# A change to a kernel

A Trainium2 kernel in Tile. Each change is traced through the code before it is run; then its result is given, and at the end why.

## The inputs

From the reference program:

~~~python
D_MODEL = 2048
BATCH = 1
SEQ = 256
DEPTH = 2
GRID_W = 64
CTX_LEN = 256
EPS = 1e-6
NA_HEADS = 16
NA_HEAD_DIM = 128
NA_WIDTH = NA_HEADS * NA_HEAD_DIM
NA_KH = 8
NA_KW = 16
SSD_HEAD_DIM = 64
SSD_WIDTH = D_MODEL
SSD_HEADS = SSD_WIDTH // SSD_HEAD_DIM
SSD_GROUPS = 8
SSD_HPG = SSD_HEADS // SSD_GROUPS
SSD_STATE = 128
SSD_CONV = 5
SSD_CHUNK = 128
SSD_XBC = SSD_WIDTH + 2 * SSD_GROUPS * SSD_STATE
SC_WIDTH = D_MODEL
SC_CONV = 3
MIX_WIDTH = NA_WIDTH + SSD_WIDTH
COL_Q = 0
COL_GATE_A = COL_Q + NA_WIDTH
COL_Z = COL_GATE_A + NA_WIDTH
COL_K = COL_Z + SSD_WIDTH
COL_V = COL_K + NA_WIDTH
COL_XBC = COL_V + NA_WIDTH
COL_DT = COL_XBC + SSD_XBC
EVEN_IN = COL_DT + 2 * SSD_HEADS
ODD_IN = 4 * SC_WIDTH
N_EVEN = (DEPTH + 1) // 2
N_ODD = DEPTH // 2
kernel_name = 'hybrid_natten_ssd_shortconv_dit'
_drawn_inputs = setup_inputs
def setup_inputs(seed: int = 0) -> dict:
    key = jax.random.key(seed)
    ks = jax.random.split(key, 21)
    nrm = jax.random.normal
    dt0 = jnp.exp(jax.random.uniform(ks[11], (N_EVEN, 2, SSD_HEADS), minval=float(np.log(1e-3)), maxval=float(np.log(1e-1))))
    return {
        'x': nrm(ks[0], (BATCH, SEQ, D_MODEL), jnp.float32),
        'c': nrm(ks[1], (BATCH, D_MODEL), jnp.float32),
        'ctx': nrm(ks[2], (BATCH, CTX_LEN, D_MODEL), jnp.float32),
        'c_ctx': nrm(ks[3], (D_MODEL,), jnp.float32),
        'ada_w': nrm(ks[4], (DEPTH, D_MODEL, 3 * D_MODEL), jnp.float32) * (0.5 * D_MODEL ** -0.5),
        'ada_b': nrm(ks[5], (DEPTH, 3 * D_MODEL), jnp.float32) * 0.02,
        'norm_g': 1.0 + 0.05 * nrm(ks[6], (DEPTH, D_MODEL), jnp.float32),
        'na_ssd_w_in': nrm(ks[7], (N_EVEN, D_MODEL, EVEN_IN), jnp.float32) * D_MODEL ** -0.5,
        'ssd_conv_w': nrm(ks[8], (N_EVEN, SSD_CONV, SSD_XBC), jnp.float32) * SSD_CONV ** -0.5,
        'ssd_conv_b': nrm(ks[9], (N_EVEN, SSD_XBC), jnp.float32) * 0.02,
        'ssd_a_log': jnp.log(jax.random.uniform(ks[10], (N_EVEN, 2, SSD_HEADS), minval=1.0, maxval=16.0)),
        'ssd_dt_bias': dt0 + jnp.log(-jnp.expm1(-dt0)),
        'ssd_d': 1.0 + 0.1 * nrm(ks[12], (N_EVEN, SSD_HEADS), jnp.float32),
        'ssd_norm_g': 1.0 + 0.05 * nrm(ks[13], (N_EVEN, SSD_WIDTH), jnp.float32),
        'q_norm_g': 1.0 + 0.05 * nrm(ks[14], (N_EVEN, NA_HEAD_DIM), jnp.float32),
        'k_norm_g': 1.0 + 0.05 * nrm(ks[15], (N_EVEN, NA_HEAD_DIM), jnp.float32),
        'na_rpb': nrm(ks[16], (N_EVEN, NA_HEADS, 2 * NA_KH - 1, 2 * NA_KW - 1), jnp.float32) * 0.1,
        'na_ssd_w_out': nrm(ks[17], (N_EVEN, MIX_WIDTH, D_MODEL), jnp.float32) * MIX_WIDTH ** -0.5,
        'sc_w_in': nrm(ks[18], (N_ODD, D_MODEL, ODD_IN), jnp.float32) * D_MODEL ** -0.5,
        'sc_conv_w': nrm(ks[19], (N_ODD, SC_CONV, SC_WIDTH), jnp.float32) * SC_CONV ** -0.5,
        'sc_w_out': nrm(ks[20], (N_ODD, SC_WIDTH, D_MODEL), jnp.float32) * SC_WIDTH ** -0.5,
    }
def setup_inputs(seed=0):
    import zlib
    import numpy as np
    out = dict(_drawn_inputs(seed))
    spreads = {}
    factors = {'ctx': 3.036,
     'ssd_conv_b': 8.0,
     'ssd_d': 7.602,
     'ssd_norm_g': 4.706,
     'q_norm_g': 8.0,
     'k_norm_g': 8.0,
     'na_rpb': 64.0}
    for name, (base, spread) in spreads.items():
        noise = np.random.default_rng([zlib.crc32(name.encode()), seed]).standard_normal(out[name].shape)
        drawn = base * np.exp(spread * noise) if base else spread * noise
        out[name] = jnp.asarray(drawn.astype(out[name].dtype))
    for name, factor in factors.items():
        out[name] = (out[name] * factor).astype(out[name].dtype)
    return out
~~~

## The kernel

This version passes the check below. Parts that the changes do not touch are left out, as marked.

~~~python
from collections import defaultdict, deque
from contextlib import ExitStack
import concourse.bass as bass
import concourse.tile as tile
from concourse import mybir
from concourse._compat import with_exitstack
F32 = mybir.dt.float32
F32R = mybir.dt.float32r
AF = mybir.ActivationFunctionType
ALU = mybir.AluOpType
AX = mybir.AxisListType
D = 2048
# ... lines 13 to 29 left out
class Plan:
# ... lines 31 to 47 left out
    def ready(self, aps):
        return max((self.w[k] for a in aps for k in self.keys(a)), default=0.0)
# ... lines 50 to 55 left out
    def cost(self, e, op, i, ins, outs):
        n = max(self.size(a) for a in ins + outs)
        if e == "PE":
            n, cols = self.size(outs[0]), outs[0].ap[0][1]
# ... lines 60 to 120 left out
def kernel_body(ctx: ExitStack, tc, x, cx, ada0, w0, adaT, w_in, w_out, sc_in, sc_out, rpb, small, const,
# ... lines 122 to 128 left out
    V, S, G, T, DMA = nc.vector, nc.scalar, nc.gpsimd, nc.tensor, nc.sync
    DMA2 = nc.scalar
    plan = Plan()
    E = plan.add
    def st(shape, tag, dt=F32, name=None):
        return sb.tile(list(shape), dt, tag=tag, name=name or tag, bufs=1)
    def drt(shape, name):
        return dr.tile(list(shape), F32, name="dram_" + name)
    GEM = (range(0, 16), range(16, 48), range(48, 64))
    NTMP, NHALF, NRAW, NW = 9, 8, 5, 3
    free_t = [st([128, 512], f"tmp{k}") for k in range(NTMP)]
    free_h = [st([128, 256], f"half{k}") for k in range(NHALF)]
    free_b = [pj.tile([128, 512], F32, tag=f"bank{k}", name=f"bank{k}", bufs=1) for k in range(8)]
# ... lines 142 to 161 left out
    two = lambda ap: ap.rearrange("p (a b) -> p a b", a=2)
    four = lambda ap: ap.rearrange("p (a b) -> p a b", a=4)
    def mm(o, l, r, start, stop):
        E(T.matmul(o, l, r, start=start, stop=stop, skip_group_check=True))
# ... lines 166 to 291 left out
    def give(pool, *bs):
        pool.extend(bs)
    W_ = lambda eng, *aps, nb=0: (eng, aps, nb)
    when = lambda f: ("if", f, 0)
# ... lines 296 to 300 left out
    C_ = lambda n: cs_[:, _coff[n][0]:_coff[n][1]]
    ident, strip, mask, mid, mhalf = C_("ident"), C_("strip"), C_("mask"), C_("mid"), C_("mhalf")
# ... lines 303 to 305 left out
    RAW, HL = {}, {}
# ... lines 307 to 311 left out
    def issue():
        while (loads or later) and (free_r or (loads and callable(loads[0]))):
# ... lines 314 to 316 left out
            if later and (not loads or (ngem[0] < loads[0][7] and len(RAW) - ngem[0] >= 5 - loads[0][7])):
                kind, key, w, r0, nb, c0, n = later.popleft()
                ngem[0] += 1
            elif loads:
                kind, key, w, r0, nb, c0, n, _ = loads.popleft()
# ... lines 322 to 363 left out
        E(V.tensor_tensor(out=Lo, in0=v, in1=H.bitcast(F32), op=ALU.subtract))
# ... lines 365 to 420 left out
    def q_proj(w, c0, nc_, rows=D):
        room[0] = 2 if w is w_in and c0 >= COL_K else 1
        nb = 1024 // nc_
        for r0 in range(0, rows, nb * 128):
# ... lines 425 to 442 left out
    E(V.scalar_tensor_tensor(out=cth, in0=cth, scalar=1.0, in1=sm[:, 0:32], op0=ALU.add, op1=ALU.mult))
    csil = st([128, 32], "csil")
    E(V.tensor_scalar(out=csil, in0=cth, scalar1=0.5, scalar2=None, op0=ALU.mult))
# ... lines 446 to 482 left out
    for r0 in (0, 1024):
# ... lines 484 to 502 left out
        E(V.tensor_scalar(out=o, in0=s, scalar1=1.0 / n, scalar2=eps, op0=ALU.mult, op1=ALU.add))
        E(G.tensor_tensor(out=o, in0=o, in1=mhalf[:, :w], op=ALU.pow))
    XS = {}
    ssq = st([128, 16], "ssq")
    def x_load(t):
        src = x if t < 2 else cx
        r0 = (t % 2) * 128
# ... lines 510 to 517 left out
    E(V.tensor_scalar(out=bs1, in0=P_("ab0")[:, 16:32], scalar1=1.0, scalar2=None, op0=ALU.add))
# ... lines 519 to 533 left out
        E(V.tensor_reduce(out=rx[:, t:t + 1], in_=ssq[:, 4 * t:4 * t + 4], axis=AX.X, op=ALU.add))
# ... lines 535 to 544 left out
        ps = bank()
# ... lines 546 to 573 left out
    def mm_ws(ps, actH, actL, H, Lo, n, first, last):
        for b in range(H.shape[-1] // 128):
# ... lines 576 to 581 left out
            mm(o, H[:, bb], actL[:, :n], False, False)
            mm(o, Lo[:, bb], actH[:, :n], False, last)
            if n == 512 or b % 2:
                pump()
    def chunk(kb0, kind, ps, first, last, lhs=None):
# ... lines 587 to 598 left out
    def proj(nc_, kind, ps, nxt, leave=False):
# ... lines 600 to 611 left out
    def ada_gen():
        bc = lambda ap: ap.unsqueeze(2).to_broadcast([128, 2, 2])
        for j in range(8):
            k2 = slice(2 * j, 2 * j + 2)
            for part, dst in ((0, A0), (1, S0)):
                if part and j in DOTS:
                    yield when(lambda: ("S", j) in got)
                    continue
                ps = None
                for q in range(4):
                    key = ("ada", j, part, q)
                    w_ = 2 if j == 0 else 4
                    if q % w_ == 0:
                        ks = [("ada", j, part, q + i) for i in range(w_)]
                        yield when(lambda: all(k in RAW for k in ks))
                        yield W_("PE", *[RAW[k][1] for k in ks], nb=0 if ps is not None else 1)
                    if ps is None:
                        ps = bank()
                    raw, v = RAW.pop(key)
                    for g in range(4):
                        mm(ps[32 * g:32 * g + 32, :256], cpad[:, 4 * q + g, :], v[:, g, :], q == 0, q == 3)
# ... lines 633 to 637 left out
                yield W_("PE", Rt)
# ... lines 639 to 643 left out
                E(V.tensor_reduce(out=p2, in_=ps[:, 256:].rearrange("p (b g c) -> p b c g", b=2, c=32)[:, :, 0:2, :],
                                  axis=AX.X, op=ALU.add))
# ... lines 646 to 651 left out
            for ts in ((0, 1), (2,), (3,)) if j == 0 else ((0, 1, 2, 3),):
                yield when(lambda: all(("xm", t, j) in got for t in ts))
                spans = [(k, slice(max(256 * k, 128 * ts[0]), min(256 * k + 256, 128 * ts[-1] + 128)))
                         for k in range(2) if {2 * k, 2 * k + 1} & set(ts)]
                o = slice(128 * ts[0], 128 * ts[-1] + 128)
                for kb in (2 * j, 2 * j + 1):
                    if j:
                        yield when(lambda: need[0] >= j or plan.t["DVE"] <= plan.t["PE"] + 600)
# ... lines 660 to 679 left out
                    give(free_t, hf)
# ... lines 681 to 693 left out
    def part_gen(j, key, t, o, p):
        yield when(lambda: j == 0 or ("part", j - 1, key, t) in got)
# ... lines 696 to 702 left out
    mrow, crow = drt([2, D], "mrow"), drt([2, D], "crow")
# ... lines 704 to 708 left out
    def rows_out(col, dst, n=16):
        yield W_("PE", col, nb=1)
        ps = bank()
# ... lines 712 to 716 left out
        E(DMA2.dma_start(dst, rowt[:n, :]))
    in_rows = lambda r: r.rearrange("(b c) -> b c", c=128)
    def dot_gen():
        yield when(lambda: "crow" in got and all(("xm", t, 7) in got for t in (2, 3)) and need[0] >= 2)
        full = []
        for c in range(2):
            yield W_("SP", crow)
            full.append(st([128, D], ("KT", "KL")[c], name=f"full{c}"))
            E(DMA.dma_start(full[c], crow[c].partition_broadcast(128)))
        part_ = statk.rearrange("p (b c h) -> p b c h", b=4, c=2)
        for j in DOTS:
            for q in range(4):
                yield when(lambda: ("dot", j, q) in RAW)
                raw = RAW["dot", j, q][0]
                yield when(lambda: need[0] >= j or plan.ready([raw]) + 2000 <= plan.t["DVE"])
# ... lines 732 to 736 left out
                RAW.pop(("dot", j, q))
                give_raw(raw)
                issue()
            k2 = slice(2 * j, 2 * j + 2)
            yield W_("DVE", statk)
            S_ = S0[:, k2, :]
# ... lines 743 to 748 stand in the diff
        yield when(lambda: ("S", DOTS[-1]) in got)
        for q, blocks in enumerate(GEM):
            for h in range(2):
# ... lines 752 to 761 stand in the diff
                    issue()
            yield W_("DVE", gp)
            p2 = lambda lo, n: (gp[:, 0, lo:lo + n], gp[:, 1, lo:lo + n])
            if q == 1:
                a, b = p2(16, 32)
                o = M1.rearrange("p r b -> p (r b)")
# ... lines 768 to 782 left out
    def rows_(j, key, t, ps, HLo, first, last):
        for k in range(2):
            kb = 2 * j + k
            tt = slice(t * 128, (t + 1) * 128)
            mm(ps, hH[kb][:, tt], HLo[0][:, k], first and k == 0, False)
            mm(ps, hL[kb][:, tt], HLo[0][:, k], False, False)
            mm(ps, hH[kb][:, tt], HLo[1][:, k], False, last and k == 1)
# ... lines 790 to 792 left out
        ps, = banks(1)
# ... lines 794 to 800 left out
    for j in range(8):
        need[0] = j
        if j == 1:
            plan.RATE = 360.0
        force(lambda: ("h", j, 0 if j == 0 else 3) in got, (urgent,) if j == 0 else (urgent, side))
        if j == 0:
# ... lines 807 to 809 left out
            for k in range(2):
                for i, (a_, w_) in enumerate(((hH, 0), (hL, 0), (hH, 1))):
                    for t in range(2):
                        mm(psk[t], a_[k][:, t * 128:(t + 1) * 128], w3[0][w_][:, k], k == 0 and i == 0, k == 1 and i == 2)
# ... lines 814 to 843 left out
    plan.RATE = Plan.RATE
    KT, KL = st([128, 4, 512], "KT", F32R), st([128, 4, 512], "KL", F32R)
    cwh = st([128, 160], "cwh")
    E(V.tensor_scalar(out=cwh, in0=P_("cw"), scalar1=0.5, scalar2=None, op0=ALU.mult))
    cbh = st([128, 32], "cbh")
    E(V.tensor_scalar(out=cbh, in0=P_("cb"), scalar1=0.5, scalar2=None, op0=ALU.mult))
    st([128, 48], "scwh")
    gqk = st([128, 1], "gqk")
    E(V.scalar_tensor_tensor(out=gqk, in0=P_("qg"), scalar=float(128 ** -0.5), in1=P_("kg"), op0=ALU.mult, op1=ALU.mult))
    vd = drt([256, 512], "vd")
    for b_ in bias:
        E(G.memset(b_.rearrange("p a b -> p (a b)")[:, 128:544], 0.0))
    dcol = P_("dcol")
    mixd = drt([32, 128, 256], "mixd")
    mH = [None] * 32
    def put_mix(i, o):
        if free_rows[0] > i % 16:
            yield W_("ACT", o)
            hl = st([128, 2, 256], f"hH{i}" if i < 16 else f"hL{i - 16}", F32R, name=f"mix{i}")
            E(S.copy(hl[:, 0], o))
            yield W_("DVE", hl[:, 0])
            E(V.tensor_tensor(out=hl[:, 1], in0=o, in1=hl[:, 0].bitcast(F32), op=ALU.subtract))
            mH[i] = hl
# ... lines 867 to 869 left out
        E(DMA2.dma_start(mixd[i], o))
# ... lines 871 to 874 left out
    def turn_v(t):
        for r in range(2):
            yield W_("SP", Vt[:, t, :])
            E(DMA.dma_start(vd.rearrange("(c r) n -> c r n", r=4)[:, 2 * t + r, :], Vt[64 * r:64 * r + 64, t, :]))
    def turned_v(a):
        yield W_("SP", vd)
        E(DMA.dma_start(Vt[:, 0:2, :], vd.rearrange("(t p) n -> p t n", p=128)))
# ... lines 882 to 886 left out
    def kq_gen(key, a, ps, nt, stat, dst, low, banked):
        for t in range(nt):
# ... lines 889 to 893 left out
            give(free_t, jk)
# ... lines 895 to 906 left out
        yield when(lambda: not (attn[0] < 8 * (a if key else 0)))
        for hp in (0, 2):
            yield W_("PE", kns[0], kns[1], nb=1)
# ... lines 910 to 915 left out
            hh = slice(hp, hp + 2)
            if key == "K":
                if hp:
                    give(free_t, kns[0], kns[1])
                i = pt.rearrange("p (h k c) -> p h k c", h=2, k=2)
                dh_, dl_ = (x_[:, hh, :].rearrange("p h (k c) -> p h k c", k=4)[:, :, 0::3, :] for x_ in (dst, low))
                E(S.copy(dh_, i))
                yield W_("DVE", dst[:, hh, :])
                E(V.tensor_tensor(out=dl_, in0=i, in1=dh_.bitcast(F32), op=ALU.subtract))
            else:
                if hp:
                    give(free_t, kns[0], kns[1])
                i, dh_, dl_ = pt, dst[:, hh, :].rearrange("p h c -> p (h c)"), low[:, hh, :].rearrange("p h c -> p (h c)")
                E(S.mul(dh_, i, gqk))
                yield W_("DVE", dst[:, hh, :])
                E(V.scalar_tensor_tensor(out=dl_, in0=i, scalar=gqk, in1=dh_.bitcast(F32), op0=ALU.mult, op1=ALU.subtract))
            give(free_b, pt)
        for t in range(2, nt):
            yield W_("PE", kns[t], nb=1)
# ... lines 935 to 937 left out
            o = slice(t * 128 - 128, t * 128)
            yield W_("ACT", pt)
            give(free_t, kns[t])
# ... lines 941 to 945 left out
    def v_gen(a, ps):
        yield when(lambda: not (attn[0] < 8 * a))
# ... lines 948 to 956 left out
    def silu2_gen(key, a, ps, dst, ok):
        yield when(lambda: ok())
        for b in range(2):
# ... lines 960 to 965 left out
            give(free_t, th)
            give(free_b, ps[b])
        got.add((key, a))
    BLOCKS = ((1, 2, slice(0, 256)), (2, 3, slice(0, 256)), (0, 0, slice(0, 160)), (3, 1, slice(96, 256)))
    PHL, VHL = [], [st([128, 4, 128], f"V{k}", F32R) for k in "HL"]
    s4s = [st([128, 8], f"s4_{k}") for k in range(4)]
    def head_gen(a, h):
        hd = 4 * a + h
# ... lines 974 to 984 stand in the diff
        sps = {}
        span = lambda qt: slice(96 * qt, 96 * qt + 416)
        def score(qt):
            ps = bank()
            o = slice(qt * 128, (qt + 1) * 128)
            k_ = span(qt)
            mm(ps[:, :416], QT[:, h, o], KT[:, h, k_], True, False)
            mm(ps[:, :416], QT[:, h, o], KL[:, h, k_], False, False)
            mm(ps[:, :416], QL[:, h, o], KT[:, h, k_], False, True)
            return ps
        def top(qt, ps):
# ... lines 996 to 1002 stand in the diff
            give(free_b, ps)
            E(V.tensor_scalar(out=s4[:, 2 + qt:3 + qt], in0=s4[:, qt:qt + 1], scalar1=-1.0, scalar2=None, op0=ALU.mult))
            yield W_("ACT", sp, s4)
            E(S.activation(sc, sc, AF.Exp, bias=s4[:, 2 + qt:3 + qt], scale=1.0, accum_out=s4[:, 4 + qt:5 + qt]))
        def scale_(qt):
            sp = sps[qt]
            E(V.reciprocal(s4[:, 6 + qt:7 + qt], s4[:, 4 + qt:5 + qt]))
            parts = ((sp[:, 0:416], sp[:, 0:416]),) if qt == 0 else ((sps[0][:, 480:512], sp[:, 96:128]),
                                                                      (sp[:, 128:512], sp[:, 128:512]))
            for o_, i_ in parts:
                E(V.tensor_scalar(out=o_, in0=i_, scalar1=s4[:, 6 + qt:7 + qt], scalar2=0.5, op0=ALU.mult, op1=ALU.mult))
        def trans(qt):
            pt = bank()
            for kt in range(3 if qt == 0 else 4):
                i_ = sps[0][:, 384:512] if qt and kt == 0 else sps[qt][:, kt * 128:(kt + 1) * 128]
                turn(pt[:, kt * 128:(kt + 1) * 128], i_)
            if qt:
                give(free_t, *[sps[k] for k in range(2)])
            return pt
        def parts_(ap, qt):
            f = ap.rearrange("p a b -> p (a b)")
            if qt == 0:
                return [(ap[:, 0:3, 0:128], slice(0, 384), 3)]
            edge = bass.AP(tensor=f.tensor, offset=f[:, 128:].offset, ap=[f.ap[0], [736, 2], [1, 32]])
            return [(ap[:, 1:4, 128:256], slice(128, 512), 3), (edge, None, 2)]
        def of(pt, sl, n):
            if sl is None:
                return bass.AP(tensor=pt.tensor, offset=pt.offset, ap=[pt.ap[0], [96, 2], [1, 32]])
            return pt[:, sl].rearrange("p (a b) -> p a b", a=n)
        yield when(lambda: ("K", a) in got and ("Q", a) in got)
        yield ("grow", 2, 0)
        yield W_("PE", KL[:, h, :], QL[:, h, :], nb=1)
# ... lines 1035 to 1037 left out
        yield W_("PE", nb=1)
# ... lines 1039 to 1045 left out
        yield when(lambda: hd < 1 or ("pv", hd - 1) in got)
# ... lines 1047 to 1050 left out
        for qt in range(2):
            yield W_("PE", sps[qt], nb=1)
            pt = trans(qt)
            yield W_("ACT", pt)
            hs_, ls_ = parts_(PH, qt), parts_(PL, qt)
            for o_, sl, n in hs_:
                E(S.copy(o_, of(pt, sl, n)))
            yield W_("DVE", *[o_ for o_, _, _ in hs_])
            for (o_, sl, n), (l_, _, _) in zip(hs_, ls_):
                E(V.tensor_tensor(out=l_, in0=of(pt, sl, n), in1=o_.bitcast(F32), op=ALU.subtract))
            give(free_b, pt)
        yield ("cap", 0, 0)
        yield when(lambda: ("V", a) in got and ("G", a) in got)
# ... lines 1064 to 1069 left out
        E(V.tensor_tensor(out=VL, in0=vh, in1=VH.bitcast(F32), op=ALU.subtract))
        yield W_("PE", PL, VL, nb=1)
        po = bank()
        for i, (kt, vt, q_) in enumerate(BLOCKS):
            mm(two(po)[:, :, q_], VH[:, vt], PHL_[:, :, kt, q_], i == 0, False)
            mm(po[:, q_], VL[:, vt], PH[:, kt, q_], False, i == 3)
        got.add(("pv", hd))
# ... lines 1077 to 1080 left out
        E(S.copy(rows4(o), cols4(po[:, 256:])))
        yield W_("DVE", o)
        E(V.tensor_tensor(out=rows4(o), in0=cols4(po[:, :256]), in1=rows4(o), op=ALU.add))
        give(free_b, po)
        E(V.tensor_tensor(out=o, in0=o, in1=gt[:, h, :], op=ALU.mult))
        attn[0] += 2
# ... lines 1087 to 1093 stand in the diff
        tt, rw = tmp(), half()
        E(DMA.dma_start(rw[:, :128], rows[0].partition_broadcast(128)))
        yield W_("ACT", ps)
        E(S.copy(tt, ps))
        give(free_b, ps)
        yield W_("PE", tt, nb=1)
# ... lines 1100 to 1110 left out
        E(V.tensor_tensor(out=v4, in0=p4[:, :, :64], in1=v4, op=ALU.add))
        give(free_b, pt)
        E(V.tensor_tensor(out=v4, in0=v4, in1=per(rw[:, :64]), op=ALU.add))
        yield W_("ACT", vm)
        E(S.activation(rw[:, 64:128], rw[:, 64:128], AF.Exp))
        E(S.activation(e, vf, AF.Abs))
        E(S.activation(e, e, AF.Exp, scale=-1.0))
        yield W_("DVE", tt)
        E(V.tensor_scalar(out=s, in0=e, scalar1=2.0, scalar2=None, op0=ALU.add))
        E(V.reciprocal(s, s))
        yield W_("DVE", tt)
        E(V.tensor_tensor(out=s, in0=s, in1=e, op=ALU.mult))
        E(V.tensor_tensor(out=s2, in0=s, in1=s, op=ALU.mult))
        E(V.tensor_scalar(out=e, in0=s2, scalar1=1.0 / 17, scalar2=None, op0=ALU.mult))
# ... lines 1125 to 1128 left out
        E(V.scalar_tensor_tensor(out=e, in0=e, scalar=1.0, in1=s, op0=ALU.add, op1=ALU.mult))
        E(V.tensor_scalar(out=vf, in0=vf, scalar1=0.0, scalar2=None, op0=ALU.max))
        E(V.scalar_tensor_tensor(out=vf, in0=e, scalar=2.0, in1=vf, op0=ALU.mult, op1=ALU.add))
        E(V.scalar_tensor_tensor(out=four(s2m), in0=v4, scalar=-1.0, in1=per(rw[:, 64:128]), op0=ALU.mult, op1=ALU.mult))
        dtm, dam, ha, hm = v4, four(s2m), s2m, vm
        E(V.tensor_copy(dtl, dtm[:, 0:2, :]))
        sS = rw
        yield W_("SP", s2m)
        E(DMA.dma_start(two(sS), strict))
        yield W_("PE", ha, sS, nb=1)
        pb = bank()
        pc = pb.rearrange("p (t c) -> p t c", t=8)
        sS2 = two(sS)
        mm(pc[:, 0:2, f], U, dam[:, 0:2, f], True, True)
        mm(pc[:, 0:2, b], L, dam[:, 0:2, b], False, True)
        for i, d_, lo in ((0, f, 0), (1, b, 1)):
            mm(pc[:, 2, d_], sS2[:, i, :], dam[:, lo, d_], False, True)
        t0 = plan.t["PE"]
        yield when(lambda: plan.t["PE"] > t0 + 2500)
        for i, d_ in ((0, f), (1, b)):
            mm(pc[:, 4:6, d_], sS2[:, i, :], dam[:, 2:4, d_], False, True)
        for d_, o, q in ((f, slice(3, 5), slice(0, 4, 3)), (b, slice(3, 6, 2), slice(1, 3))):
            mm(pc[:, o, d_], ONES, dam[:, q, d_], False, True)
        yield W_("DVE", pb)
        E(V.tensor_copy(csl, pc[:, 0:2, :]))
        E(V.tensor_scalar(out=ncs, in0=csl, scalar1=-1.0, scalar2=None, op0=ALU.mult))
# ... lines 1155 to 1158 left out
        E(V.tensor_tensor(out=wl[:, f], in0=wl[:, f], in1=dtm[:, 0, f], op=ALU.mult))
        E(V.tensor_tensor(out=wl[:, b], in0=wl[:, b], in1=dtm[:, 1, b], op=ALU.mult))
        E(V.tensor_tensor(out=wst, in0=wst, in1=dtm[:, 2:4, :], op=ALU.mult))
        give(free_h, hm, ha, sS)
        yield W_("PE", csl, nb=1)
        pr = bank()
        for t in range(2):
            turn(pr[:64, t * 128:(t + 1) * 128], csl[:, t, :])
        rw = tt
        yield W_("DVE", pr)
        E(V.tensor_copy(rw[:64, 0:256], pr[:64, :256]))
        yield W_("ACT", rw[:64, 0:256])
# ... lines 1171 to 1178 stand in the diff
        p3 = ps.rearrange("p (s t) -> p s t", s=nseg)
        yield W_("ACT", ps)
        E(S.activation(acc_, p3, AF.Identity, bias=cbh[:, ch:ch + 1], scale=cwh[:, 64 + ch:64 + ch + 1]))
        for k in (0, 1, 3, 4):
            yield W_("DVE", acc_)
            s = k - 2
# ... lines 1185 to 1192 left out
        E(V.scalar_tensor_tensor(out=o, in0=th, scalar=1.0, in1=acc_, op0=ALU.add, op1=ALU.mult))
    ssd_done = [0]
    Btm = [None]
    def make_b(s, ps):
        bts = []
        for i in range(2):
            bt, th = tmp(), tmp()
            b3, t3 = two(bt), two(th)
            yield from conv(ps[i], 16 + 2 * s + i, 2, b3, t3)
            if i == 0:
                yield when(lambda: not (ssd_done[0] < 2 * s))
# ... lines 1204 to 1206 left out
            give(free_t, th)
            bts.append(bt)
        for i in range(2):
            b3 = two(bts[i])
            yield W_("PE", bts[i], nb=1)
# ... lines 1212 to 1219 left out
            give(free_t, bts[i])
        got.add(("B", s))
    def make_c(s, ps):
        yield when(lambda: not (ssd_done[0] < 2 * s))
# ... lines 1224 to 1231 left out
    def make_x(s, gi, ps):
        xf = []
        for b in range(2):
            xt, th = tmp(), tmp()
            yield from conv(ps[b], 4 * s + 2 * gi + b, 2, two(xt), two(th))
            give(free_b, ps[b])
            conv_end(two(xt), two(th), two(xt))
            give(free_t, th)
            xf.append(xt)
        yield ("cap", 2, 0)
        yield when(lambda: ("B", s) in got and ("C", s) in got and "dt" in got and ssd_done[0] >= 2 * s)
        yield ("grow", 5, 0)
        if True:
            g = 2 * s + gi
            xw, xwl = [tmp(), tmp()], tmp()
            for b in range(2):
                i = 2 * gi + b
                yield W_("PE", xf[b], nb=1)
# ... lines 1250 to 1257 left out
                sub = lambda q: two(q)[:, :, b * 128:(b + 1) * 128].rearrange("p d (h c) -> p d h c", h=2)
# ... lines 1259 to 1265 left out
            yield W_("PE", xw[0], xw[1], nb=1)
            ph = bank()
            for t in range(2):
                mm(ph, Btm[0][:, gi, t, :], xw[t], t == 0, t == 1)
            give(free_t, *xw)
# ... lines 1271 to 1274 left out
            yield W_("PE", xwl, nb=1)
            p1 = bank()
            for d_ in range(2):
                mm(p1[:, d_ * 256:(d_ + 1) * 256], Btm[0][:, gi, 2 + d_, :], xwl[:, d_ * 256:(d_ + 1) * 256], d_ == 0, True)
            give(free_t, xwl)
            h1t = tmp()
            yield W_("DVE", p1, h0t)
            for d_ in range(2):
                E(V.tensor_tensor(out=h1t[:, d_ * 256:(d_ + 1) * 256].rearrange("p (h c) -> p h c", h=4),
                                  in0=h0t[:, d_ * 256:(d_ + 1) * 256].rearrange("p (h c) -> p h c", h=4),
                                  in1=ebc[:, d_ * 32 + 4 * g:d_ * 32 + 4 * g + 4].unsqueeze(2).to_broadcast([128, 4, 64]),
                                  op=ALU.mult))
            E(V.tensor_tensor(out=h1t, in0=p1, in1=h1t, op=ALU.add))
            give(free_b, p1)
            for b in range(2):
                i = 2 * gi + b
# ... lines 1291 to 1299 stand in the diff
                    for c in range(2):
                        hs = h0t if c == d_ else h1t
                        mm(pin[:, d_ * 256 + c * 128:d_ * 256 + (c + 1) * 128], hs[:, d_ * 256 + b * 128:d_ * 256 + (b + 1) * 128],
                           Cl[:, gi, c * 128:(c + 1) * 128], d_ == 0 and c == 0, True)
                yield W_("DVE", pin, Et)
                E(V.tensor_tensor(out=Et, in0=pin, in1=Et, op=ALU.mult))
                give(free_b, pin)
                yield W_("DVE", Et)
                E(V.scalar_tensor_tensor(out=yi[:, i, :], in0=xf[b][:, 0:256], scalar=dcol[:, 4 * s + i:4 * s + i + 1],
                                         in1=Et[:, 0:256], op0=ALU.mult, op1=ALU.add))
                E(V.tensor_tensor(out=yi[:, i, :], in0=yi[:, i, :], in1=Et[:, 256:512], op=ALU.add))
                give(free_t, Et, xf[b])
            give(free_t, h0t, h1t)
        got.add(("X", s, gi))
    def group_gen(s, gi):
        g = 2 * s + gi
        yield when(lambda: all(k in got for k in (("X", s, 0), ("X", s, 1), ("Z", s))))
        yield W_("PE", Bl, Cl, nb=1)
        pcb = bank()
        for c in range(2):
            cc = slice(c * 128, (c + 1) * 128)
            mm(pcb[:, cc], Bl[:, gi, cc], Cl[:, gi, cc], c == 0, True)
        CB = tmp()
        yield W_("DVE", pcb)
        bc = lambda ap: ap.unsqueeze(1).to_broadcast([128, 2, 128])
        for k, m in ((0, U), (1, L)):
            E(V.tensor_tensor(out=two(CB[:, k * 256:(k + 1) * 256]), in0=two(pcb[:, :256]), in1=bc(m), op=ALU.mult))
        give(free_b, pcb)
        ys, sqs, Ds, both_rows = [], [], [], []
        for b in range(2):
            yield W_("SP", csr)
# ... lines 1331 to 1338 stand in the diff
                rw = rows[hh]
                Dm, M = rw[:, 0:256], rw[:, 256:512]
                yield W_("ACT", rw)
                for c in range(2):
                    cc = slice(c * 128, (c + 1) * 128)
                    E(S.activation(M[:, cc], M[:, cc], AF.Identity, bias=ncs[:, c, 32 + h:33 + h], scale=1.0))
                yield W_("DVE", M)
                for c in range(2):
                    cc = slice(c * 128, (c + 1) * 128)
# ... lines 1348 to 1351 left out
                for c in range(2):
                    cc = slice(c * 128, (c + 1) * 128)
# ... lines 1354 to 1356 left out
                for c in range(2):
                    cc = slice(c * 128, (c + 1) * 128)
# ... lines 1359 to 1361 left out
                o = rows[0][:, hh * 256:hh * 256 + 256]
                E(V.tensor_tensor(out=o, in0=Dm, in1=M, op=ALU.mult))
                Ds.append(o)
            give(free_t, rows[1])
            if b:
                give(free_t, CB)
            both_rows.append(rows[0])
        yield W_("PE", Ds[3], nb=1)
        py = bank()
        for b in range(2):
            for c in range(2):
                for hh in range(2):
                    c0 = (2 * gi + b) * 128 + hh * 64
                    mm(py[64 * hh:64 * hh + 64, b * 256 + c * 128:b * 256 + (c + 1) * 128], xtm[:, c, c0:c0 + 64],
                       Ds[2 * b + hh][:, c * 128:(c + 1) * 128], b == 0 and c == 0, True)
        give(free_t, *both_rows)
# ... lines 1378 to 1391 left out
        E(V.tensor_tensor(out=sqs[0], in0=sqs[0], in1=sqs[1], op=ALU.add))
        give(free_h, sqs[1])
        yield ("cap", 0, 3)
        yield W_("PE", sqs[0], nb=1)
        pst = bank()
        for t in range(2):
            mm(pst[:, t:t + 1], sqs[0][:, t * 128:(t + 1) * 128], ONES[:, :1], t == 0, True)
# ... lines 1399 to 1402 left out
        E(V.tensor_scalar(out=r2, in0=pst[:, 0:2], scalar1=1.0 / 256, scalar2=4 * EPS, op0=ALU.mult, op1=ALU.add))
        give(free_b, pst)
        E(G.tensor_tensor(out=r2, in0=r2, in1=mhalf[:, :2], op=ALU.pow))
        yield W_("PE", r2, nb=1)
# ... lines 1407 to 1423 left out
    def do_g(a, nxt, leave=False):
        psG = banks(2)
        proj(512, 256, psG, nxt, leave)
        spawn(urgent, silu2_gen("G", a, psG, gt, lambda: attn[0] >= 8 * a and (a or ("K", 0) in got)), 1)
# ... lines 1428 to 1449 left out
    for k in range(2):
        W, _ = use()
        for kb in range(8 * k, 8 * k + 8):
            mm(psD, W[:, kb - 8 * k], hH[kb], kb == 0, False)
            mm(psD, W[:, kb - 8 * k], hL[kb], False, kb == KB - 1)
# ... lines 1455 to 1486 left out
    def mix_gen(ip):
        pair = (2 * ip, 2 * ip + 1)
        yield when(lambda: all(i in written or mH[i] is not None for i in pair) and free_rows[0] > (2 * ip + 1) % 16)
# ... lines 1490 to 1495 left out
        m3 = two(mx)
        E(DMA2.dma_start(m3[:, :n], mixd[i0:i0 + n].rearrange("b p c -> p b c")))
        yield W_("ACT", mx)
        for j, i in enumerate(pair):
            hl = st([128, 2, 256], f"hH{i}" if i < 16 else f"hL{i - 16}", F32R, name=f"mix{i}")
# ... lines 1501 to 1513 left out
    x1 = []
    passed = set()
    at = [0]
    def res_gen(k, c0, ps):
        cols = slice(c0, c0 + 512)
# ... lines 1519 to 1521 left out
        for t in range(2):
            yield when(lambda: at[0] >= 9 + 3 * t or k in passed)
            gb, xr = tmp(), tmp()
# ... lines 1525 to 1527 left out
        for t in range(2):
            gb, xr = g2[t]
# ... lines 1530 to 1556 left out
        E(V.scalar_tensor_tensor(out=A1, in0=M1[:, 1], scalar=1.0, in1=P_("g1"), op0=ALU.add, op1=ALU.mult))
# ... lines 1558 to 1580 left out
        E(V.tensor_reduce(out=s3, in_=ss1[:, :, 0:3], axis=AX.X, op=ALU.add))
        E(V.tensor_scalar(out=s3, in0=s3, scalar1=D * EPS, scalar2=None, op0=ALU.add))
# ... lines 1583 to 1691 left out
    for ns in ((0, 512), (1024,), (1536,)):
        pss = [banks(2) for n in ns]
        for ip in range(16):
# ... lines 1695 to 1702 left out
            if hold[0]:
# ... lines 1704 to 1709 left out
                if free_w and pos["split"] in RAW:
                    split()
                spawn(urgent, norm_gen(), 0, 1)
                for t in range(2):
                    done_ = 0
                    for q, (H, Lo) in enumerate(ws):
                        for b in range(2):
                            i = 2 * order[NTAIL + q] + b
                            tt = slice(t * 128, (t + 1) * 128)
                            for a_, w_ in ((0, H), (0, Lo), (1, H)):
                                if t and done_ == NSTOP:
                                    force(lambda: ("r", 0) in got, (urgent,))
                                mm(pss[0][t], mH[i][:, a_, tt], w_[:, b], False, NTAIL + q == 15 and b == 1 and a_ == 1)
# ... lines 1723 to 1731 left out
        if len(ns) == 2:
            force(lambda: attn[0] == 32 and not side)
            x1 += [st([128, D], "KT", name="x1a"), st([128, D], "Vt", name="x1b")]
# ... lines 1735 to 1751 left out
    ud = [drt([258, 512], f"u{i}") for i in range(4)]
# ... lines 1753 to 1755 left out
    def ordered(k, gen):
        yield when(lambda: seq[0] == k)
# ... lines 1758 to 1760 left out
        if k == 13:
            budget[0] += 4
            give(free_t, *cg, *u)
        seq[0] += 1
    def over(rows_, b):
        yield W_("PE", *rows_, nb=1)
# ... lines 1767 to 1778 left out
    def hv_gen(i, ps):
# ... lines 1780 to 1787 left out
        if i == 0:
            E(V.memset(wr[0][:2], 0.0))
            yield W_("SP", wr[0])
            for d in ud:
                z = d[0:1, :]
                E(DMA.dma_start(bass.AP(tensor=z.tensor, offset=z.offset, ap=[[257 * 512, 2], [1, 512]]), wr[0][:2]))
        yield W_("SP", *u, *wr)
        for t in range(2):
            E(DMA.dma_start(ud[i][1 + 128 * t:129 + 128 * t, :], u[t]))
        for k in range(3):
            E(DMA.dma_start(wr[k], scr[k, i * 512:(i + 1) * 512].partition_broadcast(128)))
        for t in range(2):
            yield W_("SP", *cg, ud[i])
            for k in range(2):
                E(DMA.dma_start(cg[k], ud[i][128 * t + 2 * k:128 * t + 2 * k + 128, :]))
# ... lines 1803 to 1808 left out
        give(free_t, *wr)
# ... lines 1810 to 1816 left out
    def bg_gen(i, ps):
# ... lines 1818 to 1822 left out
        for b in range(0, 4, 2):
            pt = yield from over(sg, b)
            for k in range(2):
                kb, p_ = 4 * i + b + k, pt[:, k * 256:k * 256 + 256]
                yield W_("ACT", pt)
                hl = st([128, 2, 256], f"hH{kb}", F32R, name=f"y2_{kb}")
                E(S.copy(hl[:, 0], p_))
                yield W_("DVE", hl[:, 0])
                E(V.tensor_tensor(out=hl[:, 1], in0=p_, in1=hl[:, 0].bitcast(F32), op=ALU.subtract))
                y2[kb] = hl
            give(free_b, pt)
    for i in range(4):
        for part, gen in ((1, cg_gen), (2, hv_gen), (3, gg_gen), (0, bg_gen)):
            ps = banks(2)
            kb0 = 0
            if i == 0 and part == 1:
                kb0 = 8
                ws = []
                for t in range(2):
                    for kb in range(8):
# ... lines 1843 to 1846 left out
                        tt = slice(t * 128, (t + 1) * 128)
                        for a_, w_ in ((0, H), (0, Lo), (1, H)):
                            mm(ps[t], h1[kb][a_][:, tt], w_[:, kb % 2], kb == 0 and a_ == 0 and w_ is H, False)
# ... lines 1850 to 1853 left out
                force(lambda: ("h1", kb + 1, 1) in got)
                chunk(kb, "act", ps, kb == 0, kb == KB - 2, lambda i: h1[i])
            spawn(urgent, ordered(4 * i + (1, 2, 3, 0).index(part), gen(i, ps)), 2 if i == 0 and part in (1, 2) else 0)
    def fin_gen(n, ps):
        cols = slice(n * 512, (n + 1) * 512)
        yield when(lambda: n_back[0] >= 15)
# ... lines 1860 to 1876 stand in the diff
            force(lambda: n_back[0] >= 15, (urgent, back))
        ps = banks(2)
        for kb in range(0, KB if n < 3 else KB - 6, 2):
            force(lambda: y2[kb + 1] is not None)
# ... lines 1881 to 1894 stand in the diff
def kernel(**inputs):
    import numpy as np
    import concourse.bacc as bacc
    from concourse.bass_utils import run_bass_kernel_spmd
    f = lambda n: np.asarray(inputs[n])
    chan = lambda v: np.asarray(v).reshape(-1, 128).T
    def col(v):
        o = np.zeros((128, 1), np.float32)
        o[:v.size, 0] = v.ravel()
        return o
    small = np.concatenate([
        chan(f('c')), chan(f('c_ctx')), chan(f('norm_g')[0]), chan(f('ada_b')[0]), chan(f('norm_g')[1]), chan(f('ada_b')[1]),
        chan(f('ssd_conv_w')[0]), chan(f('ssd_conv_b')[0]), chan(f('ssd_norm_g')[0]), col(f('q_norm_g')), col(f('k_norm_g')),
        chan(f('sc_conv_w')[0]), col(f('ssd_dt_bias')), col(f('ssd_a_log')),
        chan(np.repeat(f('ssd_d')[0], 64))], axis=1)
    j = np.arange(128)
    qc, kc = j // 4 + 32 * np.arange(2)[:, None], np.arange(64)
    start = np.clip(qc - 8, 0, 48)[:, :, None]
    ok = np.where((kc >= start) & (kc < start + 16), 0, -1e30).astype(np.float32)
# ... lines 1914 to 1920 stand in the diff
    const = np.concatenate([
        np.eye(128, dtype=np.float32), one((j[:, None] % 32) == np.arange(2)[None]), np.full((128, 16), -0.5, np.float32),
        ok[0, :, 32:40], ok[1, :, 24:32], le, o, le.T, ok[0, :, :32], ok[1, :, 32:]], axis=1)
    strict = np.stack([lt.T, lt], axis=1)
    ada0 = np.stack([f('ada_w')[0][q * 512:(q + 1) * 512, b + j * 256:b + j * 256 + 256].reshape(4, 128, 256).transpose(1, 0, 2)
                     for j in range(8) for b in (2048, 0) for q in range(4)]).reshape(64, 128, 1024)
    w0 = np.stack([f('na_ssd_w_in')[0][j * 256:j * 256 + 256, c:c + 512].reshape(2, 128, 512).transpose(1, 0, 2)
                   for j in range(8) for c in (COL_K, COL_V, COL_Q)]).reshape(24, 128, 1024)
    for j in (4, 5, 7):
        for q in range(4):
            k0, c0 = (q % 2) * 1024, j * 256 + (q // 2) * 128
            ada0[8 * j + 4 + q] = f('ada_w')[0][k0:k0 + 1024, c0:c0 + 128].T
    adaT = np.concatenate([f('ada_w')[0][:, 4096:], f('ada_w')[1]], axis=1).reshape(2, 1024, 64, 128).transpose(2, 0, 3, 1)
    adaT = adaT.reshape(128, 128, 1024)
    arr = {
        'x': f('x')[0], 'cx': f('ctx')[0], 'ada0': ada0, 'w0': w0, 'adaT': adaT, 'w_in': f('na_ssd_w_in')[0],
        'w_out': f('na_ssd_w_out')[0], 'sc_in': f('sc_w_in')[0], 'sc_out': f('sc_w_out')[0], 'rpb': table,
        'small': small, 'const': const, 'strict': strict,
        'rows': np.concatenate([f('ssd_dt_bias')[0].reshape(1, 64), f('ssd_a_log')[0].reshape(1, 64)], axis=1),
# ... lines 1940 to 1942 left out
    for n in _INS:
        a = np.ascontiguousarray(arr[n])
# ... lines 1945 to 1950 left out
    return r.results[0]["out_0"].reshape(1, 256, D)
~~~

## The check

Each version is built for the chip and then run in the instruction-level simulator with its race detector on. The run must end, and the outputs must be finite and agree with the reference within bounds. A version can fail by a data race, a semaphore race, a deadlock, NaN or inf, wrong values, a read of memory that it has not written, or a refusal by the build. The simulator fills memory that was never written with NaN and refuses most reads of bytes that still belong to an earlier tile. Tile gives a tile its slot at its first write; tiles of one tag take their slots in the order in which the code first writes them, while other ready work may be reordered; a deadlock over slots is found when the kernel is built.

## Change 1, to the kernel above

~~~diff
--- before.py
+++ after.py
@@ -743,6 +743,7 @@
             E(V.tensor_reduce(out=S_, in_=part_[:, 0:2], axis=AX.X, op=ALU.add))
             E(V.tensor_tensor(out=S_, in0=S_, in1=P_("ab0")[:, k2].unsqueeze(2).to_broadcast([128, 2, 2]), op=ALU.add))
             got.add(("S", j))
+    n_dot = [0]
     def gemv_gen():
         yield from rows_out(csil, crow.rearrange("r (b c) -> (r b) c", c=128), 32)
         got.add("crow")
@@ -752,10 +753,11 @@
                 yield W_("SP", crow, csb)
                 E(DMA.dma_start(csb, crow[0, h * 1024:(h + 1) * 1024].partition_broadcast(128)))
                 for m in blocks:
-                    yield when(lambda: ("gem", m, h) in RAW and plan.ready([RAW["gem", m, h][0]]) + 1500 <= plan.t["DVE"])
+                    yield when(lambda: ("gem", m, h) in RAW and (n_dot[0] < plan.t["PE"] / 9600.0 - 22 or plan.ready([RAW["gem", m, h][0]]) + 1500 <= plan.t["DVE"]))
                     yield W_("DVE", RAW["gem", m, h][0], csb)
                     raw, _ = RAW.pop(("gem", m, h))
                     ngem[0] -= 1
+                    n_dot[0] += 1
                     E(V.tensor_tensor_reduce(out=raw, in0=raw, in1=csb, scale=1.0, scalar=0.0, op0=ALU.mult, op1=ALU.add,
                                              accum_out=gp[:, h, m:m + 1]))
                     give_raw(raw)
@@ -974,11 +976,10 @@
         bt, s4 = bias[hd % 2], s4s[hd % 4]
         yield when(lambda: hd < 2 or ("pv", hd - 2) in got)
         yield W_("SP")
-        bf = bt.rearrange("p a b -> p (a b)")[:, :672]
-        for o_, c_, n_ in ((0, 0, 128), (304, 128, 64), (544, 192, 128)):
-            E(DMA.dma_start(bf[:, o_:o_ + n_], rpb[hd, :, c_:c_ + n_]))
+        bf = bt.rearrange("p a b -> p (a b)")[:, :736]
+        E(DMA.dma_start(bass.AP(tensor=bf.tensor, offset=bf.offset, ap=[bf.ap[0], [304, 3], [1, 128]]), rpb[hd]))
         yield W_("DVE", bt)
-        for o_, m_ in ((0, mask[:, 0:32]), (304, mid), (544, mask[:, 32:64])):
+        for o_, m_ in ((0, mask[:, 0:32]), (304, mid), (608, mask[:, 32:64])):
             n_ = m_.shape[-1]
             bv = bf[:, o_:o_ + 4 * n_].rearrange("p (c r) -> p c r", r=4)
             E(V.tensor_tensor(out=bv, in0=bv, in1=m_.unsqueeze(2).to_broadcast([128, n_, 4]), op=ALU.add))
@@ -996,7 +997,7 @@
             sp = sps[qt] = tmp()
             if qt == 0:
                 E(V.memset(sp[:, 416:480], 0.0))
-            b_ = bass.AP(tensor=bf.tensor, offset=bf[:, 336 * qt:].offset, ap=[bf.ap[0], [128, 2], [1, 208]])
+            b_ = bass.AP(tensor=bf.tensor, offset=bf[:, 336 * qt:].offset, ap=[bf.ap[0], [128 + 64 * qt, 2], [1, 208]])
             sc = sp[:, span(qt)]
             E(V.tensor_tensor_reduce(out=two(sc), in0=two(ps[:, :416]), in1=b_, scale=1.0,
                                      scalar=-3.0e38, op0=ALU.add, op1=ALU.max, accum_out=s4[:, qt:qt + 1]))
@@ -1087,7 +1088,7 @@
         yield from put_mix(hd, o)
     dtl, csl, wst, wl = st([128, 2, 64], "dtl"), st([128, 2, 64], "csl"), st([128, 2, 64], "wst"), st([128, 64], "wl")
     ncs, ebc = st([128, 2, 64], "ncs"), st([128, 64], "ebc")
-    csr, exr = drt([64, 256], "csr"), drt([64, 256], "exr")
+    csr, exr = drt([32, 2, 256], "csr"), drt([32, 2, 256], "exr")
     def dt_gen(ps):
         f, b = slice(0, 32), slice(32, 64)
         per = lambda ap: ap.unsqueeze(1).to_broadcast([128, 4, 64])
@@ -1171,8 +1172,10 @@
         E(S.activation(rw[:64, 256:512], pr[:64, :256], AF.Exp))
         give(free_b, pr)
         yield W_("AQ", rw)
-        E(DMA2.dma_start(csr, rw[:64, 0:256]))
-        E(DMA2.dma_start(exr, rw[:64, 256:512]))
+        for d_ in range(2):
+            E(DMA2.dma_start(csr[:, d_, :], rw[32 * d_:32 * d_ + 32, 0:256]))
+        for d_ in range(2):
+            E(DMA2.dma_start(exr[:, d_, :], rw[32 * d_:32 * d_ + 32, 256:512]))
         give(free_t, rw)
         got.add("dt")
     def conv(ps, ch, nseg, acc_, th):
@@ -1291,9 +1294,8 @@
                 yield W_("SP", exr)
                 Et = tmp()
                 for hh in range(2):
-                    e0 = exr[4 * g + 2 * b + hh, :]
-                    E(DMA.dma_start(two(Et)[64 * hh:64 * hh + 64],
-                                    bass.AP(tensor=e0.tensor, offset=e0.offset, ap=[[0, 64], [32 * 256, 2], [1, 256]])))
+                    e0 = exr[4 * g + 2 * b + hh]
+                    E(DMA.dma_start(Et[64 * hh:64 * hh + 64], e0.rearrange("d t -> (d t)").partition_broadcast(64)))
                 yield W_("PE", h1t, nb=1)
                 pin = bank()
                 for d_ in range(2):
@@ -1331,8 +1333,8 @@
             rows = []
             for hh in range(2):
                 rw = tmp()
-                r0 = csr[4 * g + 2 * b + hh, :]
-                E(DMA.dma_start(two(rw), bass.AP(tensor=r0.tensor, offset=r0.offset, ap=[[0, 128], [32 * 256, 2], [1, 256]])))
+                r0 = csr[4 * g + 2 * b + hh]
+                E(DMA.dma_start(rw, r0.rearrange("d t -> (d t)").partition_broadcast(128)))
                 rows.append(rw)
             for hh in range(2):
                 h = 4 * g + 2 * b + hh
@@ -1860,17 +1862,20 @@
         gb, o = tmp(), tmp()
         yield W_("SP", mrow[1:2])
         E(DMA.dma_start(gb, mrow[1, cols].partition_broadcast(128)))
-        for t in range(2):
-            if t:
+        for t, c0, c1 in ((0, 0, 512), (1, 0, 512)) if n < 3 else ((0, 0, 512), (1, 0, 256), (1, 256, 512)):
+            if t and not c0:
                 o = tmp()
-            yield when(lambda: n < 3 or (3, t) in at)
-            yield W_("DVE", ps[t], gb)
-            E(V.tensor_tensor(out=o, in0=ps[t], in1=gb, op=ALU.mult))
-            give(free_b, ps[t])
-            E(V.tensor_tensor(out=o, in0=o, in1=x1[t][:, cols], op=ALU.add))
-            yield W_("SP", o)
-            E(DMA.dma_start(out[t * 128:(t + 1) * 128, cols], o))
-            give(free_t, o)
+            c = slice(c0, c1)
+            yield when(lambda: n < 3 or (3, t, c1) in at)
+            yield W_("DVE", ps[t][:, c], gb)
+            E(V.tensor_tensor(out=o[:, c], in0=ps[t][:, c], in1=gb[:, c], op=ALU.mult))
+            if c1 == 512:
+                give(free_b, ps[t])
+            E(V.tensor_tensor(out=o[:, c], in0=o[:, c], in1=x1[t][:, n * 512 + c0:n * 512 + c1], op=ALU.add))
+            yield W_("SP", o[:, c])
+            E(DMA.dma_start(out[t * 128:(t + 1) * 128, n * 512 + c0:n * 512 + c1], o[:, c]))
+            if c1 == 512:
+                give(free_t, o)
         give(free_t, gb)
     for n in range(4):
         if n == 1:
@@ -1881,14 +1886,14 @@
             chunk(kb, "act", ps, kb == 0, kb == KB - 2, lambda i: (y2[i][:, 0], y2[i][:, 1]))
         spawn(urgent, fin_gen(n, ps), 3)
     ws = [use(q) for q in range(3)]
-    for t in range(2):
+    for t, c0, c1 in ((0, 0, 512), (1, 0, 256), (1, 256, 512)):
         for q, (H, Lo) in enumerate(ws):
             for b in range(2):
                 hl = y2[KB - 6 + 2 * q + b]
                 for a_, w_ in ((0, H), (0, Lo), (1, H)):
-                    mm(ps[t], hl[:, a_, t * 128:(t + 1) * 128], w_[:, b], False, q == 2 and b == 1 and a_ == 1)
+                    mm(ps[t][:, c0:c1], hl[:, a_, t * 128:(t + 1) * 128], w_[:, b, c0:c1], False, q == 2 and b == 1 and a_ == 1)
                 pump()
-        at.append((3, t))
+        at.append((3, t, c1))
         pump()
     force(lambda: not urgent, (urgent,))
 _INS = ['x', 'cx', 'ada0', 'w0', 'adaT', 'w_in', 'w_out', 'sc_in', 'sc_out', 'rpb', 'small', 'const', 'strict', 'rows', 'scr']
@@ -1914,7 +1919,8 @@
     kr, qr = np.arange(4), j % 4
     pick = lambda q, cols: f('na_rpb')[0][:, (kr - qr[:, None] + 7)[:, None, :],
                                           (np.clip(cols - qc[q][:, None], -15, 15) + 15)[:, :, None]].reshape(16, 128, -1)
-    table = np.concatenate([pick(0, kc[:32]), pick(0, kc[32:40]), pick(1, kc[24:32]), pick(1, kc[32:])], axis=2)
+    table = np.concatenate([pick(0, kc[:32]), pick(0, kc[32:40]), pick(1, kc[24:32]), np.zeros((16, 128, 64), np.float32),
+                            pick(1, kc[32:])], axis=2).reshape(16, 128, 3, 128)
     one = lambda m: m.astype(np.float32)
     le, lt = one(j[:, None] <= j[None]), one(j[:, None] < j[None])
     o = np.ones((128, 128), np.float32)
~~~

### Trace

1. The hunks in order.
 - `n_dot`: a Python counter in `gemv_gen`. It loosens one `when` and touches no buffer.
 - `head_gen` load: `bf` grows from 672 to 736 columns. Three DMAs become one with destination pattern `[304, 3], [1, 128]`. The last mask block moves from 544 to 608.
 - `top`: the second bias half starts `128 + 64 * qt` columns after the first.
 - `csr`, `exr`: DRAM `[64, 256]` becomes `[32, 2, 256]`, with two writers each and new readers for `Et` and `rw`.
 - `fin_gen` and the tail loop: for n = 3, t = 1, bank `ps[1]` is handled in halves, with markers `(3, t, c1)`.
 - Host `table`: 64 zero columns are inserted and it is reshaped to `(16, 128, 3, 128)`.

2. `n_dot`. The condition is `("gem", m, h) in RAW and (n_dot[0] < ... or plan.ready(...) ...)`. Can it let the dot run before its data exists? The RAW membership still comes first, and `yield W_("DVE", RAW["gem", m, h][0], csb)` is kept. The product is still one `tensor_tensor_reduce` with `accum_out=gp[:, h, m:m + 1]`, in the same m order. `n_dot = [0]` is bound before the generator body runs. Only emission timing moves. Tile derives the waits from the accesses, so this closes for data; slot effects depend on pump code that is left out.

3. Host table widths. `pick(0, kc[:32])` has 32·4 = 128 columns. `pick(0, kc[32:40])` has 32 and `pick(1, kc[24:32])` has 32. The zeros add 64 and `pick(1, kc[32:])` adds 128, for 384 = 3·128. Block 0 is the left band, block 1 is 64 data columns plus 64 zeros, and block 2 is the right band. `rpb[hd]` is then [128, 3, 128], matching the destination counts 128, 3, 128. The declaration of the input is left out; `arr` carries the new shape.

4. Where the DMA lands. With step 304 and runs of 128, columns 0..128, 304..432 and 608..736 are written. Masks: 32·4 = 128 columns at 0, `mid` at 304 covers 64 columns to 368, and 608 covers 128 to 736. Each mask add lies on bytes that the DMA wrote. Partition steps come from `bf.ap[0]`, so the operand is legal in form. The allocation of `bias` is left out, so whether the tile holds 736 columns is not shown.

5. What `top` reads.
 - qt = 0: offset 0, step 128, giving 0..208 and 128..336. Keys 0..128 use 0..128 and keys 384..416 use 304..336. The zeros needed are 128..304.
 - qt = 1: offset 336, step 192, giving 336..544 and 528..736. The keys are `span(1)` = 96..512. Keys 96..128 use 336..368, keys 128..304 use 368..544, keys 304..384 use 528..608, and keys 384..512 use 608..736. The alignment is right.

 Are all of 336..736 written? Columns 368..432 receive table zeros from the DMA. The rest must come from `E(G.memset(b_.rearrange("p a b -> p (a b)")[:, 128:544], 0.0))`, which the diff does not touch. It covers 128..544, so 432..544 is zero.

 That leaves 544..608: the memset stops at 544 and block 2 starts at 608. In the version before, the third DMA wrote 544..672, so the memset's end met the block exactly. The block has moved 64 columns up and nothing printed follows it.

6. Does another line write 544..608? The mask adds stop at 368 and resume at 608. The three DMAs that covered 544 are removed. Both tiles in `bias[hd % 2]` share the same memset. No other printed line writes `bias`.

 The bytes are then read on the first head: hd = 0, qt = 1, in `E(V.tensor_tensor_reduce(out=two(sc), in0=two(ps[:, :416]), in1=b_, ...))`. The second half of `b_`, 528..736, takes in 64 unwritten columns on all 128 partitions. Every schedule reaches this. If the tile has fresh memory, the bytes are NaN; if it took an earlier tile's bytes, the read is refused. Either is a read of memory that the tile never had written.

7. `csr` and `exr`. The old row was 32·d + h. The writer `csr[:, d_, :]` takes `rw[32 * d_:32 * d_ + 32, 0:256]`, so element [h, d, :] holds old row 32·d + h. The first reader, g = 0, b = 0, hh = 0, takes row 0; the last, g = 7, b = 1, hh = 1, takes 28 + 2 + 1 = 31, within 32. `rearrange("d t -> (d t)")` gives 512 contiguous values, d first, which matches the old `two(rw)` layout. `Et[64 * hh:64 * hh + 64]` gets 64 broadcast rows of 512. Writers sit on `DMA2` and readers on `DMA`. Queue order would not order them, but Tile tracks the DRAM tiles and generates the semaphores. This closes.

8. Final tail. The trips are (0, 0, 512), (1, 0, 256), (1, 256, 512) on both sides. The markers appended are (3, 0, 512), (3, 1, 256) and (3, 1, 512), and `fin_gen` waits for exactly those with n = 3. The lambda reads `t` and `c1` while the generator is suspended on that trip, so late binding does no harm. Both halves use start False onto a bank already opened by `chunk`, so no `first_mm` clears the other half.

 While VectorE reads columns 0..256 of `ps[1]`, TensorE can have writes for 256..512 due in the same bank. The Trainium skill's PSUM page says two engines on one bank and quadrant collide even at disjoint columns. Tile serialises same-bank pairs of two engines within a tensor, which orders these.

 `give(free_b, ps[t])` and `give(free_t, o)` happen only at c1 = 512, and a new `o` is taken only at c0 = 0. The output columns n·512 + c0..c1 tile the row. This closes.

9. Weighing. The tail, the DRAM relayout and the dot pacing close. The bias gap is certain: columns 544..608 are read by the first head's qt = 1 score with no printed writer, since the memset ends at 544 and the block begins at 608. If the left-out allocation reuses a tile object already filled with finite data, the result would instead be wrong values. If the tile is shorter than 736, the fault would be a bounds one. The forecast is an unwritten read, with NaN as its visible form.

Verdict before the run: it reads memory that it has not written, or goes out of bounds (chance of passing: 4 in 100).

### Result

The version read memory that it had not written, or went out of bounds.

~~~text
RuntimeError: Attempt to read data for sbuf tensor bias0_158 (id: 69) accessed memory that's partially uninitialized
~~~

## Trying a fix

Steps 5 and 6 found this fault. The message's `bias0_158` is likely `bias[0]`, the tile of head 0. At qt = 1 the operand `b_` reads columns 528 to 736, while the memset ends at 544 and block 2 begins at 608.

~~~diff
--- before.py
+++ after.py
@@ -855,5 +855,5 @@
     vd = drt([256, 512], "vd")
     for b_ in bias:
-        E(G.memset(b_.rearrange("p a b -> p (a b)")[:, 128:544], 0.0))
+        E(G.memset(b_.rearrange("p a b -> p (a b)")[:, 128:608], 0.0))
     dcol = P_("dcol")
     mixd = drt([32, 128, 256], "mixd")
~~~

The memset now meets block 2 at 608, so all 736 columns are written before head 0 reads them, and keys 304 to 384 get a bias of zero. The later DMA overwrites 304 to 432 as before. No allocation grows, and the mask add at 608 to 736 was already built, which suggests that the tile is wide enough. The remaining risk is a second fault hidden behind this read, likely in the dot pacing or the tail, where lines are left out. Chance of passing: 93 in 100.

The patched version passed the check.

The run confirms the cause and settles that the tile holds 736 columns, which the forecast inferred from the built mask add; the patched version was not run on a chip. The patch cures the fault: the bytes that are read now have a writer. It gives up no part of the change. The dot pacing and the tail passed together with it; no run tested them alone.

## Why change 1 failed

The rule that decides the case is that a VectorE instruction may not read SBUF memory never written; it comes from the check and the message. Before the change the third DMA began at the column where the memset ended, so the two met with no gap. A chip would be harmed too, by the code: leftover bytes would be added to real scores and enter the maximum and `AF.Exp`; not run.

The trace in hindsight. Steps 5 and 6 decided it, with the right columns and the right first head.

Step 6 is false in "The three DMAs that covered 544": only the third, at 544 with 128 columns, did; the others wrote 0..128 and 304..368.

Step 9 is false in "with NaN as its visible form": the visible form was a refusal of the read.

The patched version, which passes, settles step 4's doubt over the width of the tile. Step 2 rested partly on left-out pump code. Steps 7 and 8 weighed the DRAM rows and the halved bank and closed both; the patched version keeps both edits, so in the simulator neither fails.

To carry over. When a block inside a padded tile moves, list the columns that each writer covers and those that each reader takes, and check that every column read has a writer; that writer may be a one-time memset far from the edit.
